# Layer-0 down-projection block order, placement of the seven-product operand combinations, and where the GLA causal mask is kept

A Trainium2 kernel in Tile, reviewed for correctness before it was run.

## The reference

~~~python
import math
import jax, jax.numpy as jnp
from jax import lax
import numpy as np
D_MODEL = 2048
BATCH = 1
SEQ = 256
DEPTH = 2
N_A_LAYERS = DEPTH // 2
N_B_LAYERS = DEPTH - N_A_LAYERS
EPS = 1e-6
GLA_HEADS = 4
GLA_KEY_DIM = D_MODEL // 2
GLA_VAL_DIM = D_MODEL
GLA_HEAD_K = GLA_KEY_DIM // GLA_HEADS
GLA_HEAD_V = GLA_VAL_DIM // GLA_HEADS
GLA_GATE_RANK = 16
GLA_GATE_NORMALIZER = 16.0
GLA_CHUNK = 64
MOBA_HEADS = 16
MOBA_HEAD_DIM = D_MODEL // MOBA_HEADS
MOBA_BLOCK = 256
MOBA_TOPK = 3
MOBA_Q_CHUNK = 32
REL_BUCKETS = 32
REL_MAX_DISTANCE = 128
FFN_HIDDEN = ((8 * D_MODEL // 3 + 255) // 256) * 256
CONV_WIDTH = 3
kernel_name = "yoco_gla_moba_convffn_t5bias"
def rms_norm(x, w, eps=EPS):
    xf = x.astype(jnp.float32)
    y = xf * lax.rsqrt(jnp.mean(xf * xf, axis=-1, keepdims=True) + eps)
    return (y * w.astype(jnp.float32)).astype(x.dtype)
def rel_bucket(dist):
    max_exact = REL_BUCKETS // 2
    n = jnp.maximum(dist, 0)
    large = max_exact + (jnp.log(jnp.maximum(n, 1).astype(jnp.float32) / max_exact)
                         / math.log(REL_MAX_DISTANCE / max_exact)
                         * (REL_BUCKETS - max_exact)).astype(jnp.int32)
    large = jnp.minimum(large, REL_BUCKETS - 1)
    return jnp.where(n < max_exact, n, large)
def gla_mixer(x, norm_w, w_in, gk_w1, gk_w2, gk_b, o_norm_w, w_out):
    B, S, _ = x.shape
    H, dk, dv, C = GLA_HEADS, GLA_HEAD_K, GLA_HEAD_V, GLA_CHUNK
    nc = S // C
    f32 = jnp.float32
    xn = rms_norm(x, norm_w)
    proj = xn @ w_in
    q, k, v, g = jnp.split(proj, [GLA_KEY_DIM, 2 * GLA_KEY_DIM, 2 * GLA_KEY_DIM + GLA_VAL_DIM], axis=-1)
    gk = (xn @ gk_w1) @ gk_w2 + gk_b
    log_a = jax.nn.log_sigmoid(gk.astype(f32)) / GLA_GATE_NORMALIZER
    def to_chunks(t, d):
        return t.astype(f32).reshape(B, nc, C, H, d).transpose(0, 3, 1, 2, 4)
    q = to_chunks(q, dk) * (dk ** -0.5)
    k = to_chunks(k, dk)
    v = to_chunks(v, dv)
    b = jnp.cumsum(to_chunks(log_a, dk), axis=3)
    b_last = b[:, :, :, -1:, :]
    q_dec = q * jnp.exp(b)
    k_inv = k * jnp.exp(-b)
    k_end = k * jnp.exp(b_last - b)
    causal = jnp.tril(jnp.ones((C, C), dtype=bool))
    attn = jnp.where(causal, jnp.einsum('bhnqk,bhnsk->bhnqs', q_dec, k_inv), 0.0)
    o_intra = jnp.einsum('bhnqs,bhnsv->bhnqv', attn, v)
    chunk_decay = jnp.exp(b_last[:, :, :, 0, :])
    def step(state, inp):
        q_c, k_c, v_c, d_c = inp
        o_c = jnp.einsum('bhqk,bhkv->bhqv', q_c, state)
        state = state * d_c[..., None] + jnp.einsum('bhsk,bhsv->bhkv', k_c, v_c)
        return state, o_c
    xs = (jnp.moveaxis(q_dec, 2, 0), jnp.moveaxis(k_end, 2, 0),
          jnp.moveaxis(v, 2, 0), jnp.moveaxis(chunk_decay, 2, 0))
    _, o_inter = lax.scan(step, jnp.zeros((B, H, dk, dv), f32), xs)
    o = o_intra + jnp.moveaxis(o_inter, 0, 2)
    o = o.transpose(0, 2, 3, 1, 4).reshape(B, S, H, dv)
    o = rms_norm(o, o_norm_w) * jax.nn.silu(g.astype(f32)).reshape(B, S, H, dv)
    return o.reshape(B, S, GLA_VAL_DIM).astype(x.dtype) @ w_out
def conv_ffn(x, norm_w, w_up, conv_w, conv_b, w_down):
    S = x.shape[1]
    h = rms_norm(x, norm_w) @ w_up
    hp = jnp.pad(h, ((0, 0), (CONV_WIDTH - 1, 0), (0, 0)))
    acc = conv_b
    for j in range(CONV_WIDTH):
        acc = acc + conv_w[j] * hp[:, j:j + S]
    a, u = jnp.split(acc, 2, axis=-1)
    return (jax.nn.silu(a) * u) @ w_down
def shared_kv(x, norm_w, w_kv, k_norm_w):
    B, S, _ = x.shape
    H, Dh, BLK = MOBA_HEADS, MOBA_HEAD_DIM, MOBA_BLOCK
    nb = -(-S // BLK)
    s_pad = nb * BLK
    kv = rms_norm(x, norm_w) @ w_kv
    k, v = jnp.split(kv, 2, axis=-1)
    k = rms_norm(k.reshape(B, S, H, Dh), k_norm_w)
    v = v.reshape(B, S, H, Dh)
    pad = ((0, 0), (0, s_pad - S), (0, 0), (0, 0))
    k_blk = jnp.pad(k, pad).reshape(B, nb, BLK, H, Dh).transpose(0, 3, 1, 2, 4)
    v_blk = jnp.pad(v, pad).reshape(B, nb, BLK, H, Dh).transpose(0, 3, 1, 2, 4)
    k_mean = jnp.mean(k_blk.astype(jnp.float32), axis=3).astype(k_blk.dtype)
    return k_blk, v_blk, k_mean
def moba_mixer(x, norm_w, w_q, q_norm_w, w_out, k_blk, v_blk, k_mean, rel_bias):
    B, S, _ = x.shape
    H, Dh, BLK, QC = MOBA_HEADS, MOBA_HEAD_DIM, MOBA_BLOCK, MOBA_Q_CHUNK
    nb = k_blk.shape[2]
    topk = min(MOBA_TOPK, nb)
    q = (rms_norm(x, norm_w) @ w_q).reshape(B, S, H, Dh)
    q = (rms_norm(q, q_norm_w) * (Dh ** -0.5)).transpose(0, 2, 1, 3)
    bias_table = rel_bias.T
    b_idx = jnp.arange(B)[:, None, None, None]
    h_idx = jnp.arange(H)[None, :, None, None]
    blk_ids = jnp.arange(nb)
    offs = jnp.arange(BLK)
    def attend(c):
        start = c * QC
        q_c = lax.dynamic_slice_in_dim(q, start, QC, axis=2)
        t = start + jnp.arange(QC)
        own = start // BLK
        gate = jnp.einsum('bhqd,bhnd->bhqn', q_c, k_mean).astype(jnp.float32)
        gate = jnp.where(blk_ids < own, gate, -jnp.inf)
        _, sel = lax.top_k(gate, topk)
        sel_ok = jnp.arange(topk) < own
        k_sel = k_blk[b_idx, h_idx, sel]
        v_sel = v_blk[b_idx, h_idx, sel]
        pos_sel = sel[..., None] * BLK + offs
        s_sel = jnp.einsum('bhqd,bhqjkd->bhqjk', q_c, k_sel).astype(jnp.float32)
        s_sel = s_sel + bias_table[h_idx[..., None], rel_bucket(t[:, None, None] - pos_sel)]
        s_sel = jnp.where(sel_ok[:, None], s_sel, -jnp.inf)
        k_own = lax.dynamic_index_in_dim(k_blk, own, axis=2, keepdims=False)
        v_own = lax.dynamic_index_in_dim(v_blk, own, axis=2, keepdims=False)
        dist_own = t[:, None] - (own * BLK + offs)[None, :]
        s_own = jnp.einsum('bhqd,bhkd->bhqk', q_c, k_own).astype(jnp.float32)
        s_own = s_own + bias_table[:, rel_bucket(dist_own)][None]
        s_own = jnp.where(dist_own >= 0, s_own, -jnp.inf)
        scores = jnp.concatenate([s_sel.reshape(B, H, QC, topk * BLK), s_own], axis=-1)
        p = jax.nn.softmax(scores, axis=-1).astype(v_blk.dtype)
        p_sel = p[..., :topk * BLK].reshape(B, H, QC, topk, BLK)
        p_own = p[..., topk * BLK:]
        return (jnp.einsum('bhqjk,bhqjkd->bhqd', p_sel, v_sel)
                + jnp.einsum('bhqk,bhkd->bhqd', p_own, v_own))
    o = lax.map(attend, jnp.arange(S // QC))
    o = o.transpose(1, 0, 3, 2, 4).reshape(B, S, H * Dh)
    return o @ w_out
def setup_inputs(seed: int = 0) -> dict:
    key = jax.random.key(seed)
    ks = jax.random.split(key, 21)
    f32 = jnp.float32
    def nrm(k, shape, scale):
        return jax.random.normal(k, shape, f32) * scale
    def gain(k, shape):
        return 1.0 + 0.02 * jax.random.normal(k, shape, f32)
    D, KD, VD, R = D_MODEL, GLA_KEY_DIM, GLA_VAL_DIM, GLA_GATE_RANK
    HD = MOBA_HEADS * MOBA_HEAD_DIM
    F = FFN_HIDDEN
    return {
        "x": nrm(ks[0], (BATCH, SEQ, D), 1.0),
        "gla_norm": gain(ks[1], (N_A_LAYERS, D)),
        "gla_w_in": nrm(ks[2], (N_A_LAYERS, D, 2 * KD + 2 * VD), D ** -0.5),
        "gla_gk_w1": nrm(ks[3], (N_A_LAYERS, D, R), D ** -0.5),
        "gla_gk_w2": nrm(ks[4], (N_A_LAYERS, R, KD), R ** -0.5),
        "gla_gk_b": nrm(ks[5], (N_A_LAYERS, KD), 0.1),
        "gla_o_norm": gain(ks[6], (N_A_LAYERS, GLA_HEAD_V)),
        "gla_w_out": nrm(ks[7], (N_A_LAYERS, VD, D), VD ** -0.5),
        "kv_norm": gain(ks[8], (D,)),
        "kv_w": nrm(ks[9], (D, 2 * HD), D ** -0.5),
        "k_norm_w": gain(ks[10], (MOBA_HEAD_DIM,)),
        "moba_norm": gain(ks[11], (N_B_LAYERS, D)),
        "moba_w_q": nrm(ks[12], (N_B_LAYERS, D, HD), D ** -0.5),
        "moba_q_norm": gain(ks[13], (N_B_LAYERS, MOBA_HEAD_DIM)),
        "moba_w_out": nrm(ks[14], (N_B_LAYERS, HD, D), HD ** -0.5),
        "rel_bias": nrm(ks[15], (REL_BUCKETS, MOBA_HEADS), 0.2),
        "ffn_norm": gain(ks[16], (DEPTH, D)),
        "ffn_w_up": nrm(ks[17], (DEPTH, D, 2 * F), D ** -0.5),
        "ffn_conv_w": nrm(ks[18], (DEPTH, CONV_WIDTH, 2 * F), CONV_WIDTH ** -0.5),
        "ffn_conv_b": nrm(ks[19], (DEPTH, 2 * F), 0.02),
        "ffn_w_down": nrm(ks[20], (DEPTH, F, D), F ** -0.5),
    }
def reference(x, gla_norm, gla_w_in, gla_gk_w1, gla_gk_w2, gla_gk_b, gla_o_norm, gla_w_out,
              kv_norm, kv_w, k_norm_w, moba_norm, moba_w_q, moba_q_norm, moba_w_out, rel_bias,
              ffn_norm, ffn_w_up, ffn_conv_w, ffn_conv_b, ffn_w_down):
    h = x
    k_blk = v_blk = k_mean = None
    for layer in range(DEPTH):
        if layer < N_A_LAYERS:
            i = layer
            h = h + gla_mixer(h, gla_norm[i], gla_w_in[i], gla_gk_w1[i], gla_gk_w2[i],
                              gla_gk_b[i], gla_o_norm[i], gla_w_out[i])
        else:
            if layer == N_A_LAYERS:
                k_blk, v_blk, k_mean = shared_kv(h, kv_norm, kv_w, k_norm_w)
            j = layer - N_A_LAYERS
            h = h + moba_mixer(h, moba_norm[j], moba_w_q[j], moba_q_norm[j], moba_w_out[j],
                               k_blk, v_blk, k_mean, rel_bias)
        h = h + conv_ffn(h, ffn_norm[layer], ffn_w_up[layer], ffn_conv_w[layer],
                         ffn_conv_b[layer], ffn_w_down[layer])
    return h
_drawn_inputs = setup_inputs
def setup_inputs(seed=0):
    import zlib
    import numpy as np
    out = dict(_drawn_inputs(seed))
    spreads = {}
    factors = {'gla_o_norm': 4.389,
     'kv_norm': 8.0,
     'k_norm_w': 8.0,
     'moba_norm': 8.0,
     'moba_q_norm': 8.0,
     'ffn_norm': 3.051,
     'ffn_conv_b': 3.02,
     'rel_bias': 3.101}
    for name, (base, spread) in spreads.items():
        noise = np.random.default_rng([zlib.crc32(name.encode()), seed]).standard_normal(out[name].shape)
        drawn = base * np.exp(spread * noise) if base else spread * noise
        out[name] = __import__('jax').numpy.asarray(drawn.astype(out[name].dtype))
    for name, factor in factors.items():
        out[name] = (out[name] * factor).astype(out[name].dtype)
    return out
~~~

## The kernel before

This version passed the check below.

Parts that the change does not touch are left out, as marked.

~~~python
import math
from contextlib import ExitStack, nullcontext
import concourse.bass as bass
import concourse.tile as tile
from concourse import mybir
from concourse._compat import with_exitstack
F32 = mybir.dt.float32
F32R = mybir.dt.float32r
I32 = mybir.dt.int32
AF = mybir.ActivationFunctionType
OP = mybir.AluOpType
AX = mybir.AxisListType
PSUM = bass.MemoryType.PSUM
DRAM = bass.MemoryType.DRAM
D = 2048
S = 256
KT = D // 128
NP = KT // 2
KD = 1024
VD = 2048
GH = 4
HV = VD // GH
MH = 16
F = 5632
FT = F // 128
EPS = 1e-6
NEG = -3.0e38
C_GN, C_KVN, C_MN, C_FN, C_ON, C_KN, C_QN, C_CW = 0, 16, 32, 48, 80, 84, 85, 86
C_CB = C_CW + 2 * 3 * 2 * FT
NC_COLS = C_CB + 2 * 2 * FT
def _order(text):
    return [(int(k.rstrip("+^")), k[len(k.rstrip("+^")):]) for k in text.split()]
LAG = 8
UP_LAG = (8, 11)
EARLY = (1, 3)
ASIDE = (5, 7, 9, 11, 13, 15, 16)
MADE = {5: 0, 17: (1, 4), 7: 1, 9: 2, 11: 3, 19: (4, 4), 13: 5, 15: 6, 16: 7, 12: 9, 14: 11, 10: 15, 8: 10, 18: 6, 6: 4}
FIRST = "0 1+ 2 3+ 4 5+ 7+ 6 9+ 11+ 8 13+ 15+ 16+ 18 17+ 19+ 12+ 14+ 10+ 20 21"
ORDERS = [[_order(FIRST), _order("0 2 4 6 1+ 3+ 5+ 7+ 9+ 11+ 13+ 18 15^ 14+ 16+ 17^ 19+ 12^ 10+ 8^ 20 21")],
          [_order(FIRST), _order("0 1+ 3+ 5+ 2 7+ 9+ 11+ 4 13^ 15+ 16+ 17^ 6+ 18^ 19+ 12^ 14+ 10^ 8+ 20 21")]]
def _tail(order):
    return min(3, len(order) - 1 - max(i for i, (_, seven) in enumerate(order) if seven))
class WeightStream:
    AHEAD = 2
    def __init__(self, tc, raw, parts):
        self.tc, self.nc, self.raw, self.parts = tc, tc.nc, raw, parts
        self.halves = []
        self.tiles, self.split = {}, {}
        self.n_dma = self.n_split = 0
        self.cuts, self.lead = {}, {}
        self.loads, self.holds, self.row = [], {}, None
        self.slot, self.first, self.x_low = None, None, None
    def _half(self, src, deep, far, home=""):
        self.halves.append((src, deep, far, home))
    @staticmethod
    def rows(w, g, c0, n=2048):
        return w[g, 128 * c0:128 * (c0 + n)].rearrange("(p c) -> p c", p=128)
    def add(self, w, g, cols, deep):
        for c0 in range(0, cols, 2048):
            n = min(2048, cols - c0)
            rows = self.rows(w, g, c0, n)
            for o in range(0, n, 1024):
                self._half(rows[:, o:o + 1024], deep, 7)
    def add_quads(self, w, g, order, parked):
        for i, (_, seven) in enumerate(order):
            rows = self.rows(w, g, 2048 * i)
            if seven:
                self._half(rows[:, 512:1024], True, 10)
                self._half(rows[:, 1024:2048], True, 10)
                for o in (0, 1024):
                    self._half(parked[g, i][:, o:o + 1024], True, 10, seven)
            else:
                for o in (0, 1024):
                    self._half(rows[:, o:o + 1024], True, 10)
    def buffer(self, name="wraw"):
        return self.raw.tile([128, 1024], F32, name=name, tag="half")
    def start(self, engine, dst, src):
        n = len(self.loads)
        with self.tc.issue_after(self.row) if self.row and n < 32 else nullcontext():
            d = engine.dma_start(dst, src)
        self.loads.append(d.ins)
        if engine is self.nc.sync:
            self.row = d.ins
        if n in self.holds:
            self.behind(d, self.holds[n])
        return d
    def behind(self, d, n):
        self.tc.add_manual_dep(d.ins, self.loads[n].name,
                               mybir.DependencyInfo(mybir.DependencyClass.Sync, mybir.DependencyReason.DATA))
    def _dma(self, upto):
        while self.n_dma < min(upto, len(self.halves)):
            n = self.n_dma
            src, _, _, home = self.halves[n]
            width = src.shape[1]
            t = self.slot([128, 1024], F32, "sums") if home == "^" else self.buffer("ahead" if home else "wraw")
            for a, b in self.cuts.get(n, ((0, width),)):
                self.load = self.start(self.nc.sync, t[:, a:b], src[:, a:b])
                for job in self.lead.get((n, a), ()):
                    job()
            self.tiles[n] = t[:, :width]
            self.n_dma += 1
    def prefetch(self, i):
        nc = self.nc
        while self.n_split < len(self.halves):
# ... lines 105 to 110 left out
            hi = self.parts.tile([128, 1024], F32R, name="whi")
            lo = self.parts.tile([128, 1024], F32R, name="wlo")
            for a, b in ((0, 512), (512, 1024)) if n < 4 else ((0, src.shape[1]),):
                with self.tc.issue_after(self.first) if n + a else nullcontext():
                    self.high = nc.scalar.copy(hi[:, a:b], src[:, a:b])
                with nullcontext() if n + a else self.tc.issue_after(self.x_low):
                    self.low = nc.vector.tensor_sub(lo[:, a:b], src[:, a:b], hi[:, a:b].bitcast(F32))
            self.split[n] = (hi, lo)
# ... lines 119 to 124 left out
def trunk(ctx: ExitStack, tc: tile.TileContext, xT, cst, msk, w1p, w2a, w_k, w_qa, w_v2, w_v, w_gt, w_got2, w_got,
          w_up02, w_up0, w_dn0, w_kk, w_kv, w_mq2, w_mq, w_mot, w_up12, w_up1, w_dn1, rel, out):
    nc = tc.nc
    V, A, T = nc.vector, nc.scalar, nc.tensor
    keep = ctx.enter_context(tc.tile_pool(name="keep", bufs=1))
    big = ctx.enter_context(tc.tile_pool(name="big", bufs=33))
    raw = ctx.enter_context(tc.tile_pool(name="raw", bufs=10))
    parts = ctx.enter_context(tc.tile_pool(name="parts", bufs=4))
    tmp = ctx.enter_context(tc.tile_pool(name="tmp", bufs=6))
    small = ctx.enter_context(tc.tile_pool(name="small", bufs=2))
    acc_ps = ctx.enter_context(tc.tile_pool(name="acc_ps", bufs=3, space=PSUM))
    mis_ps = ctx.enter_context(tc.tile_pool(name="mis_ps", bufs=2, space=PSUM))
    dram = ctx.enter_context(tc.tile_pool(name="dram", bufs=1, space=DRAM))
    def slot(shape, dt, name):
        return big.tile(shape, dt, name=name, tag="slot")
    def temp(name, shape=(128, 2, S), dt=F32):
        return tmp.tile(list(shape), dt, name=name, tag="temp")
    def bank(name, shape):
        return mis_ps.tile(list(shape), F32, name=name, tag="bank")
    ws = WeightStream(tc, raw, parts)
    ahead = [[(g, i) for g, order in enumerate(orders) for i, (_, seven) in enumerate(order) if seven]
             for orders in ORDERS]
    parked = []
    for layer, todo in enumerate(ahead):
        t = dram.tile([len(todo), 128, 2048], F32, name=f"tsum{layer}")
        parked.append({at: t[n] for n, at in enumerate(todo)})
    plan = [(w_v2, 1, 16384), (w_k, 2, 8192), (w_qa, 2, 8192), (w_v, 2, 8192), (w_gt, 4, 8192), (w_got2, 1, 16384), (w_got, 2, 8192),
            (w_up02, 1, 16384), (w_up0, FT // 2 - 2, 8192), (w_dn0, 2, None),
            (w_mq2, 1, 16384), (w_mq, 2, 8192), (w_kk, 4, 8192), (w_kv, 4, 8192), (w_mot, 4, 8192),
            (w_up12, 1, 16384), (w_up1, FT // 2 - 2, 8192), (w_dn1, 2, None)]
    for w, groups, cols in plan:
        for g in range(groups):
            if cols:
                ws.add(w, g, cols, False)
            else:
                layer = int(w is w_dn1)
                ws.add_quads(w, g, ORDERS[layer][g], parked[layer])
    ws.slot = slot
    hs = [slot([128, 2, 2, S], F32, f"h{p}") for p in range(NP // 2)]
    h = [hs[p // 2][:, p % 2] for p in range(NP)]
    cs = keep.tile([128, NC_COLS], F32, name="cs")
    mk = keep.tile([128, 128], F32, name="mk")
    ones = keep.tile([128, 128], F32R, name="ones")
    kqw = keep.tile([128, 1], F32, name="kqw")
    mhalf = keep.tile([128, 8], F32, name="mhalf")
    V.memset(ones.bitcast(F32), 1.0)
    idle = bank("junk", (128, 512))
    zero, one = (nc.const_aps.tensor_like(v, like, F32).bitcast(F32R)
                 for v, like in ((0.0, idle[:, :]), (1.0, ones[:, :])))
    for _ in range(10):
        T.matmul(idle, one, zero, start=True, stop=True)
    gn = keep.tile([128, KT], F32, name="gn")
    V.memset(mhalf, -0.5)
    def load_x(p):
        for i in range(2) if p == 0 else (slice(0, 2),):
            ws.start(nc.sync if p else A, h[p][:, i], xT[p].rearrange("a (b c) -> a b c", b=2)[:, i])
    ws.cuts = {n: ((0, 512), (512, 1024)) for n in range(2)}
    for p, at in ((0, (0, 0)), (1, (1, 512)), (2, (3, 0)), (3, (5, 0)), (4, (7, 0)), (5, (9, 0)), (6, (11, 0)),
                  (7, (13, 0))):
        ws.lead.setdefault(at, []).append(lambda p=p: load_x(p))
    w1f = slot([128, KT, 16], F32, "w1f")
    w2s = slot([17, KD], F32, "w2s")
    def load_rest():
        ws.holds.update((len(ws.loads) + i, 12) for i in range(4))
        ws.start(nc.sync, w1f.rearrange("a b c -> a (b c)"), w1p)
        ws.start(nc.sync, w2s, w2a)
        ws.start(nc.sync, cs, cst)
        ws.start(nc.sync, mk, msk)
    ws.lead[15, 0] = [load_rest]
    ws.lead[0, 0].append(lambda: nc.sync.dma_start(gn, cst[:, C_GN:C_GN + KT]))
    ws._dma(6)
    A.preload_act_table_set("natural_log_exp_and_others")
    tri = mk.bitcast(I32)
    def col(c):
        return gn[:, c - C_GN:c - C_GN + 1] if C_GN <= c < C_GN + KT else cs[:, c:c + 1]
    def make_xw(p, c, name):
        x = slot([128, 2, 2 * S], F32R, name)
        for i in range(2):
            n = col(c + 2 * p + i)
            if ws.x_low:
                hi = A.activation(x[:, i, :S], h[p][:, i, :], AF.Copy, scale=n)
                ws.first = ws.first or hi.ins
            else:
                V.tensor_scalar(x[:, i, :S], h[p][:, i, :], n, None, op0=OP.mult)
            low = V.scalar_tensor_tensor(x[:, i, S:], h[p][:, i, :], n, x[:, i, :S].bitcast(F32),
                                         op0=OP.mult, op1=OP.subtract)
            ws.x_low = ws.x_low or low.ins
        return x
    def add_squares(p, acc):
        if p == 0:
            A.activation(acc, h[p], AF.Square)
        else:
            sq = temp("hsq")
            A.activation(sq, h[p], AF.Square)
            V.tensor_add(acc, acc, sq)
    def rsqrt(dst, src, scale, shape):
        m = temp("rs_m", shape)
# ... lines 222 to 241 left out
    def column_rstd(acc):
# ... lines 243 to 249 left out
        m, r = (small.tile([128, 2], F32, name=n) for n in ("mean_h", "col_h"))
        V.tensor_scalar(m[:, :, None], y[:, :, 0:1], 1.0 / D, EPS, op0=OP.mult, op1=OP.add)
        nc.gpsimd.tensor_tensor(r, m, mhalf[:, :2], op=OP.pow)
        return r
    cur = [0]
    later = []
    def after(steps, job):
        later.append((cur[0] + steps, job))
    def make_ahead(layer, w, steps):
        def work(at):
            two = [ws.buffer("ahead") for _ in range(2)]
            b12, b11, b22, b21 = (t[:, o:o + 512] for t in two for o in (0, 512))
            jobs = [lambda: V.tensor_sub(b22, b22, b12), lambda: V.tensor_sub(b12, b12, b11),
                    lambda: V.tensor_add(b11, b22, b11), lambda: V.tensor_sub(b21, b21, b11)]
            src = ws.rows(w, at[0], 2048 * at[1])
            for t, o in zip(two, (0, 1024)):
                with tc.issue_after(ws.load.ins):
                    nc.sync.dma_start(t, src[:, o:o + 1024])
            def turn(job):
                with tc.issue_after(ws.low.ins):
                    job()
            def store():
                for t, o in zip(two, (0, 1024)):
                    nc.gpsimd.dma_start(parked[layer][at][:, o:o + 1024], t)
            for i, job in enumerate(jobs):
                after(5 + i, lambda job=job: turn(job))
            after(8, store)
        for i, at in zip(steps, ahead[layer], strict=True):
            after(i, lambda at=at: work(at))
    def after_high():
        return tc.issue_after(ws.high.ins)
    def after_low():
        return tc.issue_after(ws.low.ins)
    def step(less=0):
        due = [job for at, job in later if at <= cur[0]]
        later[:] = [(at, job) for at, job in later if at > cur[0]]
        for job in due:
            job()
# ... lines 288 to 290 left out
    def gemm_tok(xs, groups=1):
        out_ = [acc_ps.tile([128, 2, 512], F32, name="acc") for _ in range(groups)]
        for q0 in range(0, KT, 2):
            for ps in out_:
                hi, lo = step()
                for ks in ((0,), (1,)) if cur[0] < 5 and groups > 1 else ((0, 1),):
                    tiles_ = [(q0 + k, t, k * 512) for k in ks for t in range(2)]
                    for x0 in (0, S):
                        for kt, t, c in tiles_:
                            T.matmul(ps[:, t, :], xs(kt)[:, x0 + 128 * t:x0 + 128 * t + 128], hi[:, c:c + 512],
                                     start=kt == 0 and x0 == 0, stop=False)
                    for kt, t, c in tiles_:
                        T.matmul(ps[:, t, :], xs(kt)[:, 128 * t:128 * t + 128], lo[:, c:c + 512],
                                 start=False, stop=kt == KT - 1)
        ws.prefetch(cur[0])
        return out_ if groups > 1 else out_[0]
    def square(y, x, spread=False):
        def row(m, copy):
# ... lines 309 to 314 left out
        for m in range(4):
            if spread:
                after(2 + m, lambda m=m: row_behind(m))
            else:
                row(m, nc.gpsimd.tensor_copy)
    def squares(name, xs):
        x, y = slot([128, 2, 512], F32, name + "T"), slot([128, 4, S], F32, name)
# ... lines 322 to 328 left out
    def bc(r):
        return r[:, None, :S].to_broadcast([128, 2, S])
    def split(dst_hi, dst_lo, src):
        A.copy(dst_hi, src)
        V.tensor_sub(dst_lo, src, dst_hi.bitcast(F32))
    class Norm:
        def __init__(self, c, name, rows=False):
            self.c, self.name, self.rows, self.xs = c, name, rows, {}
            self.acc = None
        def operand(self, p):
            self.xs[p] = make_xw(p, self.c, self.name)
        def squares(self, p):
            if self.acc is None:
                self.acc = slot([128, 2, S], F32, "acc_sq")
            add_squares(p, self.acc)
# ... lines 344 to 346 left out
        def close(self):
# ... lines 348 to 350 left out
            self.col = column_rstd(self.acc)
    make_ahead(0, w_dn0, [24 + 9 * i for i in range(len(ahead[0]))])
    nrm = Norm(C_GN, "xw", rows=True)
    for p in range(2):
# ... lines 355 to 387 left out
    for t in (w2t, zst):
        ws.behind(nc.gpsimd.memset(t.bitcast(F32), 0.0), -1)
    smask = slot([128, 2 * S], F32, "smask")
    nc.gpsimd.memset(smask, 1.0)
    nc.gpsimd.memset(smask.rearrange("p (c j) -> p c j", j=64)[:, :, 0:1], 0.0)
    zaug = slot([17, S], F32, "zaug")
    nc.gpsimd.memset(zaug, 1.0)
    la = [slot([128, 2, 2 * S], F32, f"la{i}") for i in range(2)]
    ng = [slot([128, 2, 2 * S], F32, f"ng{i}") for i in range(2)]
# ... lines 397 to 429 left out
    def gate_split():
        V.tensor_mul(w1f, w1f, gn[:, :, None].to_broadcast([128, KT, 16]))
        A.copy(w2t[0:17], w2s)
        A.copy(w2t[64:81], w2s)
# ... lines 434 to 453 left out
    def key(hd, k):
        b = bcum[hd]
        d = small.tile([128, 2, 2, 4], F32, name="dec", bufs=4)
        last = chunks(b)[:, :, :, 63:64]
        A.activation(d[:, 0, :, :, None], last, AF.Exp)
        A.activation(d[:, 1, :, :, None], last, AF.Exp, scale=-1.0)
        ke = slot([128, 2, 2, 128], F32, "kie")
        qk = slot([128, 2, 2 * S], F32, "qq")
        eb, db = temp("eb", (128, 2, 2, 64)), temp("db")
        with after_high():
            A.activation(eb, tiles(b)[:, :, :, 64:], AF.Exp, scale=-1.0)
        with after_low():
            V.tensor_mul(ke[:, :, :, 64:], tiles(k)[:, :, :, 64:], eb)
        V.tensor_sub(chunks(db)[:, :, :3], last[:, :, :3].to_broadcast([128, 2, 3, 64]), chunks(b)[:, :, :3])
        A.activation(db[:, :, :192], db[:, :, :192], AF.Exp)
        V.tensor_mul(ke[:, :, :, :64], tiles(k)[:, :, :, :64], tiles(db)[:, :, :, :64])
        V.tensor_mul(qk[:, :, 384:448], ke[:, :, 0, :64], d[:, 0, :, 1:2].to_broadcast([128, 2, 64]))
        V.tensor_mul(qk[:, :, 448:512], k[:, :, 64:128], db[:, :, 64:128])
        kie.append(ke)
        qq.append(qk)
        dec.append(d)
    def key_turn(g, ps):
        y = turned(ps, "k", nrm.col)
        for i in range(2):
            after(LAG + i, lambda i=i: key(2 * g + i, y[:, 2 * i:2 * i + 2]))
    for g in range(2):
        ps = gemm_tok(xs)
        after(0, lambda g=g, ps=ps: key_turn(g, ps))
    att = slot([128, 2, 512], F32, "att")
    nc.gpsimd.memset(att, 0.0)
    attr = [slot([128, 2, 512], F32R, f"attr{i}") for i in range(2)]
    heads = [{} for _ in range(GH)]
    def gla_scores(hd):
        ke, qk = kie[hd], qq[hd]
        sp = bank("sT", (128, 384))
        jobs = [(0, 128, lambda a: ke[:, a, 0], 0), (128, 256, lambda a: qk[:, a, 384:512], 256),
                (256, 384, lambda a: ke[:, a, 1], 128)]
        for c0, c1, lhs, q0 in jobs:
            for a in range(2):
                T.matmul(sp[:, c0:c1], lhs(a), qk[:, a, q0:q0 + c1 - c0], start=a == 0, stop=a == 1)
        at = att[:, hd % 2, :]
        for c0 in (0, 256):
            V.copy_predicated(at[:, c0:c0 + 128], tri, sp[:, c0:c0 + 128])
        A.copy(at[:, 128:256], sp[:, 128:256])
        split(attr[hd % 2][:, 0, :384], attr[hd % 2][:, 1, :384], at[:, :384])
    def gla_values(hd):
        p, v = attr[hd % 2], vg[hd]
        o, ss = slot([128, 2, 512], F32, "o"), small.tile([128, 2], F32, name="ss_o", bufs=4)
        for t, blocks in enumerate(((0,), (128, 256))):
            op = bank("oT", (128, 512))
            todo = [(i, c, xi, vi) for i, c in enumerate(blocks) for xi, vi in ((0, 0), (1, 0), (0, 1))]
            for n, (i, c, xi, vi) in enumerate(todo):
                T.matmul(op, p[:, xi, c:c + 128], v[i][:, vi, :], start=n == 0, stop=n == len(todo) - 1)
            A.copy(o[:, t, :], op)
            A.activation(temp("osq", (128, 512)), op, AF.Square, accum_out=ss[:, t:t + 1])
        heads[hd]["o"], heads[hd]["ss"] = o, ss
    def gla_norm(hd):
        ss = heads[hd].pop("ss")
        r = small.tile([128, 2], F32, name="r_o", bufs=4)
        V.tensor_scalar(ss, ss, 1.0 / HV, EPS, op0=OP.mult, op1=OP.add)
        nc.gpsimd.tensor_tensor(r, ss, mhalf[:, :2], op=OP.pow)
        heads[hd]["r"] = r
    def query(hd, q):
# ... lines 517 to 523 left out
        V.tensor_mul(qk[:, :, 320:384], qk[:, :, 192:256], dec[hd][:, 0, :, 2:3].to_broadcast([128, 2, 64]))
        own = tiles(qk[:, :, :S])[:, :, :, :64]
        V.tensor_mul(own, own, dec[hd][:, 1, :, 0::2, None].to_broadcast([128, 2, 2, 64]))
        for lag, job in ((2, gla_scores), (9 if hd == 3 else 4, gla_values), (11 if hd == 3 else 6, gla_norm)):
            after(lag, lambda job=job, hd=hd: job(hd))
    qcol = small.tile([128, 2], F32, name="qcol", bufs=1)
    def query_turn(g, ps):
        if g == 0:
            V.tensor_scalar(qcol, nrm.col, 1.0 / 16.0, None, op0=OP.mult)
        y = turned(ps, "q", qcol)
        for i in range(2):
# ... lines 535 to 559 left out
        for i in range(2):
            after(LAG + i, lambda i=i: gate_out(2 * g + i, y[:, 2 * i:2 * i + 2]))
    for g in range(4):
        ps = gemm_tok(xs)
        after(0, lambda g=g, ps=ps: gate_turn(g, ps))
    def project(xs, kts, norms, two):
        def join(p, y):
            with after_low():
                V.tensor_add(h[p], h[p], y)
            for n in norms:
                n.feed(p)
        def turn(g, ps):
            y = squares("out", [ps[:, t, :] for t in range(2)])
            for i in range(2):
                after(LAG + i, lambda i=i: join(2 * g + i, y[:, 2 * i:2 * i + 2]))
        for g, ps in enumerate(gemm_tok(xs, 2) if two else ()):
            after(3 * g, lambda g=g, ps=ps: turn(g, ps))
        for g in (2, 3) if two else range(4):
            ps = gemm_tok(xs)
            after(0, lambda g=g, ps=ps: turn(g, ps))
        for n in norms:
            after(LAG + 3, n.close)
    combos, rooms_of = {}, {}
    rooms = []
    aside = dram.tile([2, len(ASIDE), 128, 768], F32R, name="aside")
    def room(k, hid_k, kept):
        n = len(combos)
        if n % 4 < 3:
            rooms.append(slot([128, 4, 2, 128], F32R, "comb"))
            combos[k] = [(rooms[-1][:, f, 0], rooms[-1][:, f, 1]) for f in range(3)]
        else:
            combos[k] = [(c[:, 3, 0], c[:, 3, 1]) for c in rooms[-3:]]
        combos[k].append((hid_k[:, 0, 128:S], hid_k[:, 0, S + 128:]) if kept else
                         (rooms[-1][:, 3, 0], rooms[-1][:, 3, 1]))
        return rooms[-1] if n % 4 < 3 else None
    def sums(halves_):
        (a0, a1), (b0, b1) = halves_
        t = temp("comb", (128, 4, 128))
        V.tensor_add(t[:, 0], a1, b1)
        V.tensor_sub(t[:, 1], t[:, 0], a0)
        V.tensor_sub(t[:, 2], a0, a1)
        V.tensor_sub(t[:, 3], b0, t[:, 1])
        return t
    def combine(k, hid_k, halves_, kept=True):
        own = room(k, hid_k, kept) if k not in combos else rooms_of[k]
        t = sums(halves_)
        if own is not None and not kept:
            return split(own[:, :, 0], own[:, :, 1], t)
        if own is not None:
            split(own[:, 0:3, 0], own[:, 0:3, 1], t[:, 0:3])
        else:
            for f in range(3):
                split(*combos[k][f], t[:, f])
        split(*combos[k][3], t[:, 3])
    def put_aside(layer, k, hid_k, halves_):
        t = sums(halves_)
        c = slot([128, 3, 2, 128], F32R, "aside")
        split(c[:, :, 0], c[:, :, 1], t[:, 0:3])
        nc.gpsimd.dma_start(aside[layer, ASIDE.index(k)], c.rearrange("a b c d -> a (b c d)"))
        split(hid_k[:, 0, 128:S], hid_k[:, 0, S + 128:], t[:, 3])
    def take_back(layer, k, hid_k):
        own = room(k, hid_k, True)
        nc.gpsimd.dma_start(own[:, 0:3].rearrange("a b c d -> a (b c d)"), aside[layer, ASIDE.index(k)])
    def combine_parts(k, hid, kept):
        t = temp("whole")
        with tc.issue_after(ws.low.ins):
            V.tensor_add(t, hid[k][:, :, :S], hid[k][:, :, S:])
        combine(k, hid[k], [(t[:, i, :128], t[:, i, 128:]) for i in range(2)], kept)
    def ffn(layer, nrm, then):
        xs = rows(nrm.xs)
        hid = []
        combos.clear()
        cw = C_CW + layer * 3 * 2 * FT
        cb = C_CB + layer * 2 * FT
        def turn_up(g, ps):
            x = slot([128, 2, 512], F32, "uT")
# ... lines 636 to 661 left out
        def gate(g, jj, au):
            with after_high():
                A.activation(au[:, 0, :], au[:, 0, :], AF.Silu)
            with after_low():
                V.tensor_mul(au[:, 0, :], au[:, 0, :], au[:, 1, :])
            if jj == 0:
                hid.append(slot([128, 2, 2 * S], F32R, "hid"))
            split(hid[g][:, jj, :S], hid[g][:, jj, S:], au[:, 0, :])
            whole[jj] = (au[:, 0, :128], au[:, 0, 128:])
            if jj and (g in EARLY or g in ASIDE):
                two = [whole[0], whole[1]]
                after(1, lambda: combine(g, hid[g], two) if g in EARLY else put_aside(layer, g, hid[g], two))
        whole = {}
        for g, ps in enumerate(gemm_tok(xs, 2)):
            after(7 * g, lambda g=g, ps=ps: turn_up(g, ps))
        for g in range(2, FT // 2):
            ps = gemm_tok(xs)
            after(max(8 - g // 2, 0), lambda g=g, ps=ps: turn_up(g, ps))
        then(hid)
    def down(layer, hid, ready, jobs):
        sevens = [{k for k, seven in order if seven} for order in ORDERS[layer]]
        done = set(EARLY)
        for b, order in enumerate(ORDERS[layer]):
            new = [k for k, seven in order if seven and k not in done]
            done |= set(new)
            todo = dict(jobs.get(b, {}))
            for k in MADE:
                if k not in new:
                    continue
                kept = k in sevens[-1]
                at, lag = MADE[k] if isinstance(MADE[k], tuple) else (MADE[k], 0)
                if lag:
                    todo.setdefault(at, []).append(
                        lambda k=k, kept=kept: rooms_of.update({k: room(k, hid[k], kept)}))
                todo.setdefault(at + lag, []).append(
                    (lambda k=k: take_back(layer, k, hid[k])) if k in ASIDE else
                    (lambda k=k, kept=kept: combine_parts(k, hid, kept)))
            low = acc_ps.tile([128, 2, 512], F32, name="acc")
            p = {2: low[:, 0], 3: low[:, 1], 4: bank("p4", (128, 512)), 8: bank("p8", (128, 512))}
            left = dict.fromkeys(range(1, 9), 0)
            for k, seven in order:
                for n in ((1, 5, 7, 6, 4, 3, 2) if seven else (2, 3, 4, 8, 2, 3, 4, 8)):
                    left[n] += 3
            begun = set()
            def prods(*todo):
                w = step()
                for n, _, _ in todo:
                    if n not in p:
                        two = acc_ps.tile([128, 2, 512], F32, name="acc")
                        p.update({n: two[:, 0], {1: 6, 5: 7}[n]: two[:, 1]})
                for xi, wi in ((0, 0), (1, 0), (0, 1)):
                    for n, x, f in todo:
                        left[n] -= 1
                        T.matmul(p[n], x[xi], w[wi][:, 512 * f:512 * f + 512], start=n not in begun, stop=left[n] == 0)
                        begun.add(n)
# ... lines 717 to 719 left out
            def comb(k, f):
                return combos[k][f]
            last = max(i for i, (k, seven) in enumerate(order) if seven)
            tail = [k for k, _ in order[len(order) - _tail(order):]]
            for i, (k, seven) in enumerate(order[:len(order) - len(tail)]):
                for job in todo.get(i, ()):
                    job()
                if seven:
# ... lines 728 to 730 left out
                    prods((7, comb(k, 2), 0), (4, part(k, 1, 1), 1))
                else:
                    for a in range(2):
                        prods(*((n, part(k, a, t), f)
# ... lines 735 to 745 left out
    def u_sums(p, r):
        u3 = temp("u3", (128, 512))
        if r is None:
            r = [temp(f"c{i}", (128, 512)) for i in (0, 1)] + [u3, temp("c3", (128, 512))]
            A.copy(r[0], p[1])
# ... lines 751 to 766 left out
    hscr = dram.tile([2, 128, D], F32, name="hscr")
    def turn_h(p):
# ... lines 769 to 772 left out
        for m in range(4):
            for i in range(2):
                c0 = 256 * p + 128 * i + 32 * m
                with tc.issue_after(ws.load.ins):
                    nc.sync.dma_start(to[:, :, c0:c0 + 32], x[32 * m:32 * m + 32, i])
    def last_down(hid):
        def ready(b, p):
            r = []
            for t in range(2):
                for c in range(2):
                    x = temp("res", (128, 512))
                    nc.gpsimd.dma_start(x, hscr[t, :, 1024 * b + 512 * c:1024 * b + 512 * c + 512])
                    r.append(x)
            u_sums(p, r)
            def end(c, ns):
                for t, n in enumerate(ns):
                    x = r[2 * t + c]
                    c0 = 1024 * b + 512 * c
                    if b and n == 3:
                        for o, q in ((0, A), (256, nc.sync)):
                            V.tensor_add(x[:, o:o + 256], x[:, o:o + 256], p[n][:, o:o + 256])
                            q.dma_start(out[t, :, c0 + o:c0 + o + 256], x[:, o:o + 256])
                        continue
                    V.tensor_add(x, x, p[n])
                    store = nc.gpsimd if n == 2 and not b else A if n == 8 else nc.sync
                    store.dma_start(out[t, :, c0:c0 + 512], x)
            return end
        down(1, hid, ready, {})
    hspill = dram.tile([NP, 128, 2 * S], F32, name="hspill")
    def park(p):
        nc.gpsimd.dma_start(hspill[p], h[p].rearrange("a b c -> a (b c)"))
    def first_down(hid, nrm):
        rscr = dram.tile([4, 2, 2, 32, 4, 256], F32, name="rscr")
        sums_back = {}
        def ready(b, p):
            r = u_sums(p, None)
            def end(c, ns):
                for t, n in enumerate(ns):
# ... lines 811 to 823 left out
        def store(q, xs):
            for f in range(2):
                for m in range(4):
                    with tc.issue_after(ws.load.ins):
                        nc.sync.dma_start(rscr[q // 2, f, :, :, m].rearrange("c b x -> b c x"),
                                          xs[f][32 * m:32 * m + 32].rearrange("b (c x) -> b c x", c=2))
        def fetch(q):
            sums_back[q] = y = temp("rsum", (128, 512))
            nc.gpsimd.dma_start(y.rearrange("p (m x) -> p m x", m=4),
                                rscr[q // 2, :, :, :, :, 128 * (q % 2):128 * (q % 2) + 128]
                                .rearrange("f c b m x -> (f c b) m x"))
# ... lines 835 to 838 left out
        def load_back(m):
            hs[m] = slot([128, 2, 2, S], F32, "h")
            for q in (2 * m, 2 * m + 1):
                h[q] = hs[m][:, q % 2]
                nc.gpsimd.dma_start(h[q], hspill[q].rearrange("a (b c) -> a b c", b=2))
        jobs = {}
        for i, job, n in ((0, load_back, 0), (0, load_back, 1), (4, back, 0), (4, back, 1), (5, back, 2), (5, back, 3),
# ... lines 846 to 862 left out
    bscr = dram.tile([MH, 384], F32, name="bscr")
    def bias_rows():
        rl = small.tile([MH, 32], F32, name="rl", bufs=1)
        nc.gpsimd.dma_start(rl, rel)
        def rows_():
            brow = temp("brow", (MH, 384))
            nc.gpsimd.memset(brow, NEG)
            nc.gpsimd.tensor_copy(brow[:, 127:143], rl[:, 0:16])
            for bucket, d0, d1 in _buckets()[16:]:
                nc.gpsimd.tensor_copy(brow[:, 127 + d0:127 + d1], rl[:, bucket:bucket + 1].to_broadcast([MH, d1 - d0]))
            after(2, lambda: nc.gpsimd.dma_start(bscr, brow))
        after(3, rows_)
    def bias_tile(g):
        t = slot([128, 4, S], F32, "bias")
        s = bscr[:]
        nc.gpsimd.dma_start(t, bass.AP(tensor=s.tensor, offset=s.offset + 4 * g * 384,
                                       ap=[[1, 128], [384, 4], [1, S]]))
        bias.append(t)
    qkscr = dram.tile([8, 4, 32, 4, 256], F32, name="qkscr")
    turns = iter(range(8))
    def head_norm(ps, name):
# ... lines 884 to 891 left out
        ss = small.tile([128, 8], F32, name="ss")
# ... lines 893 to 895 left out
        rr, step = small.tile([128, 8], F32, name="rr"), small.tile([128, 8], F32, name="rstep")
# ... lines 897 to 903 left out
        def scale():
            with after_low():
                V.scalar_tensor_tensor(step, rr, -0.5, rr, op0=OP.mult, op1=OP.mult)
                V.tensor_mul(step, step, ss)
                V.scalar_tensor_tensor(rr, step, 1.5, rr, op0=OP.add, op1=OP.mult)
                V.tensor_mul(u, u, rr[:, :, None, None].to_broadcast([128, 8, 4, 32]))
        def turn_squares():
            flat, x_ = t_.rearrange("p c n t b -> p (c n t b)"), x.rearrange("p c x -> p (c x)")
# ... lines 912 to 914 left out
        def store():
            for m in range(4):
                with tc.issue_after(ws.load.ins):
                    nc.sync.dma_start(qkscr[n, :, :, m].rearrange("c b x -> b c x"), x[32 * m:32 * m + 32])
        def load():
            with tc.issue_after(ws.load.ins):
                nc.sync.dma_start(y, qkscr[n].rearrange("c b m x -> (c b) (m x)"))
        after(1, root)
        after(2, scale)
# ... lines 924 to 946 left out
    qf, kf, ox = [], [], []
    pts = [None] * MH
    p0s, p1s = [], []
    def softmax(hd):
# ... lines 951 to 958 left out
        st = small.tile([128, 4], F32, name="st")
# ... lines 960 to 968 left out
        for t, (c0, c1) in enumerate(((0, 128), (128, 384))):
            V.tensor_scalar(s[:, c0:c1], s[:, c0:c1], st[:, 2 + t:3 + t], None, op0=OP.mult)
        pts[hd] = s
    turned = dram.tile([MH, 12, 32, 128], F32, name="turned")
    def turn(hd):
# ... lines 974 to 977 left out
        for m in range(4):
            nc.gpsimd.dma_start(to[m], t[32 * m:32 * m + 32, 0].rearrange("b (f a) -> b f a", a=32))
        nc.gpsimd.dma_start(t[:, 1].rearrange("k (j q) -> k j q", j=3),
                            turned[hd].rearrange("(j f) b q -> (f b) j q", f=4))
# ... lines 982 to 1089 left out
def kernel(**inputs):
# ... lines 1091 to 1132 left out
    args = [nc.dram_tensor(n, v.shape, mybir.dt.from_np(v.dtype), kind="ExternalInput").ap()
            for n, v in arrays.items()]
    args.append(nc.dram_tensor("out_0_dram", (2, 128, D), F32, kind="ExternalOutput").ap())
# ... lines 1136 to 1141 left out
~~~

## The change

The change makes hidden group 18 use the seven-product scheme in the first column pass of layer 0's FFN down projection as well, so `MADE` and `FIRST` become per-layer tables. To avoid one more 4 KiB slot, the fifteenth set of combinations is placed in the unused fourth quarters of the last two combination rooms plus a small permanent tile `spare`. Space for `spare` comes from dropping the permanent mask tile `mk`. The causal mask now sits in the unused last 128 columns of the GLA `att` buffer.

~~~diff
--- before.py
+++ after.py
@@ -33,12 +33,14 @@
 LAG = 8
 UP_LAG = (8, 11)
 EARLY = (1, 3)
 ASIDE = (5, 7, 9, 11, 13, 15, 16)
-MADE = {5: 0, 17: (1, 4), 7: 1, 9: 2, 11: 3, 19: (4, 4), 13: 5, 15: 6, 16: 7, 12: 9, 14: 11, 10: 15, 8: 10, 18: 6, 6: 4}
-FIRST = "0 1+ 2 3+ 4 5+ 7+ 6 9+ 11+ 8 13+ 15+ 16+ 18 17+ 19+ 12+ 14+ 10+ 20 21"
-ORDERS = [[_order(FIRST), _order("0 2 4 6 1+ 3+ 5+ 7+ 9+ 11+ 13+ 18 15^ 14+ 16+ 17^ 19+ 12^ 10+ 8^ 20 21")],
-          [_order(FIRST), _order("0 1+ 3+ 5+ 2 7+ 9+ 11+ 4 13^ 15+ 16+ 17^ 6+ 18^ 19+ 12^ 14+ 10^ 8+ 20 21")]]
+MADE = ({5: 0, 17: (1, 4), 7: 1, 9: 2, 11: 3, 19: (4, 4), 13: 5, 15: 6, 16: 7, 12: 9, 14: 11, 18: 12, 10: 15, 8: 10},
+        {5: 0, 17: (1, 4), 7: 1, 9: 2, 11: 3, 19: (4, 4), 13: 5, 15: 6, 16: 7, 12: 9, 14: 11, 10: 15, 8: 10, 18: 6, 6: 4})
+FIRST = ("0 1+ 2 3+ 4 5+ 7+ 6 9+ 11+ 13+ 15+ 8 16+ 17+ 19+ 12+ 14+ 18+ 10+ 20 21",
+         "0 1+ 2 3+ 4 5+ 7+ 6 9+ 11+ 8 13+ 15+ 16+ 18 17+ 19+ 12+ 14+ 10+ 20 21")
+ORDERS = [[_order(FIRST[0]), _order("0 2 4 6 1+ 3+ 5+ 7+ 9+ 11+ 13+ 18 15^ 14+ 16+ 17^ 19+ 12^ 10+ 8^ 20 21")],
+          [_order(FIRST[1]), _order("0 1+ 3+ 5+ 2 7+ 9+ 11+ 4 13^ 15+ 16+ 17^ 6+ 18^ 19+ 12^ 14+ 10^ 8+ 20 21")]]
 def _tail(order):
     return min(3, len(order) - 1 - max(i for i, (_, seven) in enumerate(order) if seven))
 class WeightStream:
     AHEAD = 2
@@ -162,9 +164,8 @@
     ws.slot = slot
     hs = [slot([128, 2, 2, S], F32, f"h{p}") for p in range(NP // 2)]
     h = [hs[p // 2][:, p % 2] for p in range(NP)]
     cs = keep.tile([128, NC_COLS], F32, name="cs")
-    mk = keep.tile([128, 128], F32, name="mk")
     ones = keep.tile([128, 128], F32R, name="ones")
     kqw = keep.tile([128, 1], F32, name="kqw")
     mhalf = keep.tile([128, 8], F32, name="mhalf")
     V.memset(ones.bitcast(F32), 1.0)
@@ -184,18 +185,16 @@
         ws.lead.setdefault(at, []).append(lambda p=p: load_x(p))
     w1f = slot([128, KT, 16], F32, "w1f")
     w2s = slot([17, KD], F32, "w2s")
     def load_rest():
-        ws.holds.update((len(ws.loads) + i, 12) for i in range(4))
+        ws.holds.update((len(ws.loads) + i, 12) for i in range(3))
         ws.start(nc.sync, w1f.rearrange("a b c -> a (b c)"), w1p)
         ws.start(nc.sync, w2s, w2a)
         ws.start(nc.sync, cs, cst)
-        ws.start(nc.sync, mk, msk)
     ws.lead[15, 0] = [load_rest]
     ws.lead[0, 0].append(lambda: nc.sync.dma_start(gn, cst[:, C_GN:C_GN + KT]))
     ws._dma(6)
     A.preload_act_table_set("natural_log_exp_and_others")
-    tri = mk.bitcast(I32)
     def col(c):
         return gn[:, c - C_GN:c - C_GN + 1] if C_GN <= c < C_GN + KT else cs[:, c:c + 1]
     def make_xw(p, c, name):
         x = slot([128, 2, 2 * S], F32R, name)
@@ -479,9 +478,11 @@
     for g in range(2):
         ps = gemm_tok(xs)
         after(0, lambda g=g, ps=ps: key_turn(g, ps))
     att = slot([128, 2, 512], F32, "att")
-    nc.gpsimd.memset(att, 0.0)
+    nc.gpsimd.memset(att[:, :, :384], 0.0)
+    nc.gpsimd.dma_start(att[:, 0, 384:], msk)
+    tri = att[:, 0, 384:].bitcast(I32)
     attr = [slot([128, 2, 512], F32R, f"attr{i}") for i in range(2)]
     heads = [{} for _ in range(GH)]
     def gla_scores(hd):
         ke, qk = kie[hd], qq[hd]
@@ -580,19 +581,23 @@
         for n in norms:
             after(LAG + 3, n.close)
     combos, rooms_of = {}, {}
     rooms = []
+    spare = keep.tile([128, 2, 128], F32R, name="spare")
     aside = dram.tile([2, len(ASIDE), 128, 768], F32R, name="aside")
     def room(k, hid_k, kept):
         n = len(combos)
-        if n % 4 < 3:
+        own = n > 14 or n % 4 < 3 and n < 14
+        if own:
             rooms.append(slot([128, 4, 2, 128], F32R, "comb"))
             combos[k] = [(rooms[-1][:, f, 0], rooms[-1][:, f, 1]) for f in range(3)]
+        elif n == 14:
+            combos[k] = [(c[:, 0], c[:, 1]) for c in (rooms[-2][:, 3], rooms[-1][:, 3], spare)]
         else:
             combos[k] = [(c[:, 3, 0], c[:, 3, 1]) for c in rooms[-3:]]
         combos[k].append((hid_k[:, 0, 128:S], hid_k[:, 0, S + 128:]) if kept else
                          (rooms[-1][:, 3, 0], rooms[-1][:, 3, 1]))
-        return rooms[-1] if n % 4 < 3 else None
+        return rooms[-1] if own else None
     def sums(halves_):
         (a0, a1), (b0, b1) = halves_
         t = temp("comb", (128, 4, 128))
         V.tensor_add(t[:, 0], a1, b1)
@@ -684,13 +689,13 @@
         for b, order in enumerate(ORDERS[layer]):
             new = [k for k, seven in order if seven and k not in done]
             done |= set(new)
             todo = dict(jobs.get(b, {}))
-            for k in MADE:
+            for k in MADE[layer]:
                 if k not in new:
                     continue
                 kept = k in sevens[-1]
-                at, lag = MADE[k] if isinstance(MADE[k], tuple) else (MADE[k], 0)
+                at, lag = MADE[layer][k] if isinstance(MADE[layer][k], tuple) else (MADE[layer][k], 0)
                 if lag:
                     todo.setdefault(at, []).append(
                         lambda k=k, kept=kept: rooms_of.update({k: room(k, hid[k], kept)}))
                 todo.setdefault(at + lag, []).append(
~~~

## The check

The check is the build for the chip, then a run in the instruction-level simulator with its race detector on. The run must end, and the outputs must be finite and agree with the reference within bounds. The ways it can end:

A. it passes
B. a data race: two accesses to the same memory (SBUF, PSUM or DRAM) that nothing orders, a PSUM bank conflict among them
C. a semaphore race: a wait that different increments can meet, or an increment or clear that is not ordered with a wait and can change what the wait sees
D. deadlock or hang: instructions wait on each other for ever, whether the build finds the cycle, the simulator stops, or the run times out
E. NaN or inf turns up in an output or on the way
F. wrong values: finite, but they differ from the reference by more than the check allows
G. a read of memory that was never written or still holds another tile's data, or an access out of bounds
H. the build refuses the kernel: no space, an operand or instruction that the hardware rules do not allow, or a check of the builder such as low-precision accumulation
I. the chip stops the program with an error

## The review, before the run

**Mask in `att`.** The memset writes `att[:, :, :384]` and the DMA writes `att[:, 0, 384:]`, so the two are disjoint. `gla_scores` writes `at[:, 0:128]`, `[128:256]` and `[256:384]`, and the split reads `at[:, :384]`, so nothing overwrites the mask. `tri` is an AP of `att`, so Tile orders the DMA before `copy_predicated` and keeps the slot alive. `att[:, 1, 384:]` is never written, and no shown line reads it. Safe.

**Load bookkeeping.** `load_rest` now starts three loads and `holds` covers three. Later `ws.loads` indices shift by one, which only moves ordering edges. `make_ahead(0, ...)` takes its length from `ahead[0]`, now 30, so the strict zip holds. The last work is queued at 24 + 9·29 = 285 and its store 8 steps later. The down projection starts after about 304 steps, and the block belongs to pass 1. Safe.

**Space.** `keep` loses 512 B per partition (`mk`) and gains 1024 B (`spare`). SBUF is nearly full: 33, 10 and 8 buffers of 4 KiB plus 6 of 2 KiB already make 216 KiB. A refusal is possible, but dropping `mk` looks sized for this.

**Slots.** Pass 0 of layer 0 holds 22 `hid` slots plus rooms for n = 0,1,2,4,5,6,8,9,10,12,13. That is 11 rooms and 33 slots in all, the same count as before. The twelfth room comes in pass 1, after early `hid` tiles have retired, as before. No new deadlock is visible.

**Room contents, layer 0.** This is the place that deserves the least trust. `n = len(combos)` at each `room` call runs as follows:

- 1→0 and 3→1 (EARLY), 5→2, 17→3, 7→4, 9→5, 11→6, 19→7.
- 13→8, 15→9, 16→10, 12→11.
- 14→12 (index 11), 18→13 (index 12), 10→14 (index 15).
- In pass 1, 8→15.

For 18, `kept = k in sevens[-1]` is False, because layer 0's second order lists a plain `18`. Its raw `hid` must survive for pass 1, so its fourth combination goes to `(rooms[-1][:, 3, 0], rooms[-1][:, 3, 1])`. `combine` fills it through `split(own[:, :, 0], own[:, :, 1], t)`. In the earlier tables every seven-product group of a first pass was also in the last pass, so `kept` was always True there and every room's fourth quarter was free.

At index 15, group 10 reaches `elif n == 14` and takes `(rooms[-2][:, 3], rooms[-1][:, 3], spare)`. `rooms[-2]` belongs to 14, which is kept, so that quarter is free. `rooms[-1]` belongs to 18, and its quarter holds 18's live fourth combination. `combine_parts` runs at once, and its loop `split(*combos[k][f], t[:, f])` with f = 1 overwrites that quarter.

In `FIRST[0]`, `18+` is at index 18 and `10+` at 19. The order is therefore 18 writes (12), 10 overwrites (15), 18's products read (18). Tile orders all three accesses faithfully, so there is no race and no uninitialised byte. The matmul simply multiplies 10's second combination where 18's fourth belongs.

**Size of the error.** The fourth combination mixes four hidden blocks and its replacement mixes three. The difference has variance near 7σ² over 128 contraction rows, against 5632 rows of σ² in the full sum. √(7·128/5632) is about 0.4 of the FFN term in the output quadrant fed by that product, for 1024 columns of layer 0. The error carries on through layer 1 and is far above rounding.

**Layer 1.** n = 12 and 13 are 14 and 10, both kept, so group 6 at n = 14 finds free quarters. 18 and 8 then get their own rooms. Safe.

**Numerics otherwise.** The hi/lo splits and accumulation counts follow the same formulas. `left` is counted from the order itself.

Chances: A 4%, B 1%, C 1%, D 2%, E 1%, F 83%, G 1%, H 6%, I 1%.
Forecast: F

## The result

The version gave wrong values.

~~~text
output 0 (1, 256, 2048): relative error 5.809e-01 (under 2e-2 is asked for); farthest at (0, 78, 247): 37.727928161621094 for -5.6369805335998535
~~~

## The repair

A later version passed the same check. Against the failing version:

~~~diff
--- before.py
+++ after.py
@@ -28,21 +28,21 @@
 C_GN, C_KVN, C_MN, C_FN, C_ON, C_KN, C_QN, C_CW = 0, 16, 32, 48, 80, 84, 85, 86
 C_CB = C_CW + 2 * 3 * 2 * FT
 NC_COLS = C_CB + 2 * 2 * FT
 def _order(text):
     return [(int(k.rstrip("+^")), k[len(k.rstrip("+^")):]) for k in text.split()]
 LAG = 8
 UP_LAG = (8, 11)
 EARLY = (1, 3)
 ASIDE = (5, 7, 9, 11, 13, 15, 16)
-MADE = ({5: 0, 17: (1, 4), 7: 1, 9: 2, 11: 3, 19: (4, 4), 13: 5, 15: 6, 16: 7, 12: 9, 14: 11, 18: 12, 10: 15, 8: 10},
+MADE = ({5: 0, 17: (1, 4), 7: 1, 9: 2, 11: 3, 19: (4, 4), 13: 5, 15: 6, 16: 7, 12: 9, 14: 11, 8: 12, 10: 15},
         {5: 0, 17: (1, 4), 7: 1, 9: 2, 11: 3, 19: (4, 4), 13: 5, 15: 6, 16: 7, 12: 9, 14: 11, 10: 15, 8: 10, 18: 6, 6: 4})
-FIRST = ("0 1+ 2 3+ 4 5+ 7+ 6 9+ 11+ 13+ 15+ 8 16+ 17+ 19+ 12+ 14+ 18+ 10+ 20 21",
+FIRST = ("0 1+ 2 3+ 4 5+ 7+ 6 9+ 11+ 13+ 15+ 18 16+ 17+ 19+ 12+ 14+ 8+ 10+ 20 21",
          "0 1+ 2 3+ 4 5+ 7+ 6 9+ 11+ 8 13+ 15+ 16+ 18 17+ 19+ 12+ 14+ 10+ 20 21")
 ORDERS = [[_order(FIRST[0]), _order("0 2 4 6 1+ 3+ 5+ 7+ 9+ 11+ 13+ 18 15^ 14+ 16+ 17^ 19+ 12^ 10+ 8^ 20 21")],
           [_order(FIRST[1]), _order("0 1+ 3+ 5+ 2 7+ 9+ 11+ 4 13^ 15+ 16+ 17^ 6+ 18^ 19+ 12^ 14+ 10^ 8+ 20 21")]]
 def _tail(order):
     return min(3, len(order) - 1 - max(i for i, (_, seven) in enumerate(order) if seven))
 class WeightStream:
     AHEAD = 2
     def __init__(self, tc, raw, parts):
         self.tc, self.nc, self.raw, self.parts = tc, tc.nc, raw, parts
~~~

## Why

**The fault.** `18+` in `FIRST[0]` makes group 18 a seven-product group in layer 0's first pass. Layer 0's second order still lists a plain `18`. So `kept = k in sevens[-1]` is False for it, and its raw `hid` has to survive for the second pass. Its fourth combination therefore goes into its own room, by `(rooms[-1][:, 3, 0], rooms[-1][:, 3, 1])`.

The new branch in `room` takes that same quarter as free:

`combos[k] = [(c[:, 0], c[:, 1]) for c in (rooms[-2][:, 3], rooms[-1][:, 3], spare)]`

**Order of events in layer 0, first pass.** `n = len(combos)` counts the sets of combinations already placed:

- Groups 1, 3, 5, 17, 7, 9, 11, 19, 13, 15, 16, 12 take n = 0 to 11.
- 14 takes n = 12 at index 11 and gets its own room.
- 18 takes n = 13 at index 12 and gets its own room. `combine` fills all four quarters with `split(own[:, :, 0], own[:, :, 1], t)`.
- 10 takes n = 14 at index 15. `rooms[-1]` is 18's room. The loop `split(*combos[k][f], t[:, f])` at f = 1 writes 10's second combination over 18's fourth.
- 18's products run at index 18 of `FIRST[0]`, and 10's at index 19.

So the product that uses 18's fourth combination multiplies 10's second one. All three accesses name the same live tile and are ordered by dependencies. Every byte is written and belongs to that tile. The race detector and the memory checks therefore have nothing to report, and only the comparison fails, with 5.809e-01.

**The repair.** It swaps groups 8 and 18 in layer 0's first pass. `18` becomes plain at index 12, `8+` takes index 18, and `MADE[0]` carries `8: 12` instead of `18: 12` and `8: 10`. Layer 0's second order lists `8^`, so 8 has `kept` True and its fourth combination goes into `hid[8]`. No later step needs the raw block of `hid[8]` that this replaces, because 8 is now a seven-product group in both passes. The rooms at n = 12 and 13 now belong to 14 and 8, both kept, so both fourth quarters are free when 10 arrives.

No room is made in layer 0's second pass any more, because 8 was its only new group there. The number of seven-product blocks stays 15 in each pass.

This cures the fault for these tables. `room` itself is unchanged and still does not test whether the quarters it borrows are in use. It depends on the groups just before n = 14 being kept.

The mask in `att`, the three loads in `load_rest` and `spare` stand unchanged in the version that passed. They are not the fault. The n = 14 rule stands unchanged too; it did harm because one of the rooms it borrowed from belonged to a group that was not kept.

**Not settled.** No run isolates the overwrite, and 5.809e-01 is not derived from it. The lines that issue the products with `comb(k, 3)` are left out. The not-kept path of `combine` was unused in the earlier tables and goes unused again after the repair. The runs therefore do not separately clear it, though its shapes read correctly. By reading, leaving 18 as it was and making 10 at index 19, after 18's products are issued, would put the overwrite after the last read; not run.

## On a chip

Yes: the wrong operand is written and read in a properly ordered sequence, so a chip would compute the same wrong products and report no error. This rests on the code, namely the two uses of `rooms[-1][:, 3]` and the order of indices 12, 15 and 18, and on the comparison with the reference.

## The review in hindsight

The review was right and named the cause. The deciding step was to evaluate `kept` for the newly promoted group against layer 0's second order. It found that 18 is plain there, then numbered the `room` calls until group 10 landed on n = 14 with 18's room as `rooms[-1]`. It also compared write and read positions (12, 15, 18), which rules out the case where the overwrite comes after the last read.

One detail is loose. It puts the error in "the output quadrant fed by that product, for 1024 columns of layer 0". Each product is 512 columns wide, by `w[wi][:, 512 * f:512 * f + 512]`, and 1024 is the width of the whole pass. The estimate of 0.4 was for the FFN term in one quadrant. It serves as a size argument, and it does not predict the measured figure.

## What to carry to other kernels

When a change borrows an unused part of another buffer, list for every owner the condition under which that part is unused, and evaluate it with the new tables. A schedule table that promotes an item can change a flag that was constant before, such as `kept` here, and make the borrowed part live. An ordered overwrite inside one live tile passes race and memory checks, so number the allocations and compare the position of the overwrite with the position of the last read.
